# A change to a kernel

A Trainium2 kernel in Tile. Each change is traced through the code before it is run; then its result is given, and at the end why.

## The inputs

From the reference program:

~~~python
D_MODEL = 1024
BATCH = 1
SEQ = 512
DEPTH = 1
DEC_BATCH = 1
DEC_SEQ = 64
PAST_LEN = 512
CHUNK = 64
D_A = D_MODEL
D_B = D_MODEL
CONV_A_WIDTH = 3
CONV_B_WIDTH = 31
D_FF = 2816
D_IN = 3 * D_A + 2 * D_B + 2 * D_MODEL
EPS = 1e-6
kernel_name = "hybrid_streaming_conv_encoder_step"
_drawn_inputs = setup_inputs
def setup_inputs(seed: int = 0) -> dict:
    key = jax.random.key(seed)
    k = jax.random.split(key, 24)
    f32 = jnp.float32
    def nrm(kk, shape, scale):
        return jax.random.normal(kk, shape, f32) * scale
    def gain(kk, shape):
        return 1.0 + 0.02 * jax.random.normal(kk, shape, f32)
    L = DEPTH
    return {
        "x_prompt": nrm(k[0], (BATCH, SEQ, D_MODEL), 1.0),
        "x_sample": nrm(k[1], (DEC_BATCH, DEC_SEQ, D_MODEL), 1.0),
        "cache_conv_a": nrm(k[2], (L, DEC_BATCH, CONV_A_WIDTH - 1, D_A), 1.0),
        "cache_conv_b": nrm(k[3], (L, DEC_BATCH, CONV_B_WIDTH - 1, D_B), 1.0),
        "ffn1_norm": gain(k[4], (L, D_MODEL)),
        "ffn1_w_gate_up": nrm(k[5], (L, D_MODEL, 2 * D_FF), D_MODEL ** -0.5),
        "ffn1_w_down": nrm(k[6], (L, D_FF, D_MODEL), D_FF ** -0.5),
        "mix_norm": gain(k[7], (L, D_MODEL)),
        "w_in": nrm(k[8], (L, D_MODEL, D_IN), D_MODEL ** -0.5),
        "conv_a_w": nrm(k[9], (L, CONV_A_WIDTH, D_A), CONV_A_WIDTH ** -0.5),
        "conv_b_w": nrm(k[10], (L, CONV_B_WIDTH, D_B), CONV_B_WIDTH ** -0.5),
        "conv_b_bias": nrm(k[11], (L, D_B), 0.02),
        "conv_b_ln_g": gain(k[12], (L, D_B)),
        "conv_b_ln_b": nrm(k[13], (L, D_B), 0.02),
        "w_a_out": nrm(k[14], (L, D_A, D_MODEL), D_A ** -0.5),
        "w_b_out": nrm(k[15], (L, D_B, D_MODEL), D_B ** -0.5),
        "w_out": nrm(k[16], (L, D_MODEL, D_MODEL), D_MODEL ** -0.5),
        "ffn2_norm": gain(k[17], (L, D_MODEL)),
        "ffn2_w_gate_up": nrm(k[18], (L, D_MODEL, 2 * D_FF), D_MODEL ** -0.5),
        "ffn2_w_down": nrm(k[19], (L, D_FF, D_MODEL), D_FF ** -0.5),
        "final_norm": gain(k[20], (D_MODEL,)),
    }
def setup_inputs(seed=0):
    import zlib
    import numpy as np
    out = dict(_drawn_inputs(seed))
    spreads = {}
    factors = {'ffn1_norm': 4.79,
     'conv_b_bias': 5.01,
     'conv_b_ln_g': 46.387,
     'conv_b_ln_b': 45.075,
     'ffn2_norm': 8.0,
     'final_norm': 8.704,
     'cache_conv_a': 5.662}
    for name, (base, spread) in spreads.items():
        noise = np.random.default_rng([zlib.crc32(name.encode()), seed]).standard_normal(out[name].shape)
        drawn = base * np.exp(spread * noise) if base else spread * noise
        out[name] = __import__('jax').numpy.asarray(drawn.astype(out[name].dtype))
    for name, factor in factors.items():
        out[name] = (out[name] * factor).astype(out[name].dtype)
    return out
~~~

## The kernel

This version passes the check below.

~~~python
from contextlib import ExitStack, contextmanager
import concourse.bass as bass
import concourse.tile as tile
from concourse import mybir
from concourse._compat import with_exitstack
F32 = mybir.dt.float32
F32R = mybir.dt.float32r
I32 = mybir.dt.int32
AF = mybir.ActivationFunctionType
ALU = mybir.AluOpType
P = 128
D = 1024
KT = D // P
DFF = 2816
FT = DFF // P
SEQ = 512
DSEQ = 64
T = SEQ + DSEQ
H = T // 2
EPS = 1e-6
WA, WB = 3, 31
HA, HB = WA - 1, WB - 1
LA = HA + SEQ + HA + DSEQ
LB = HB + SEQ + HB + DSEQ
R_N1, R_NM, R_N2, R_NF = 0, 1, 2, 3
R_CA = 4
R_CB = R_CA + WA
R_BIAS = R_CB + WB
R_LG, R_LB = R_BIAS + 1, R_BIAS + 2
R_HA = R_LB + 1
R_HB = R_HA + HA
NPAR = R_HB + HB
NHIST = 2 * HB + 2 * HA
GROUPS = (range(0, FT // 2), range(FT // 2, FT))
LATE = range(4, KT)
@with_exitstack
def tile_encoder_step(
    ctx: ExitStack,
    tc: tile.TileContext,
    x, params, ffn1_gu, ffn1_dn, w_in, w_a_out, w_b_out, w_out, ffn2_gu, ffn2_dn,
    y, hist,
):
    nc = tc.nc
    cpool = ctx.enter_context(tc.tile_pool(name="cpool", bufs=1))
    wraw = ctx.enter_context(tc.tile_pool(name="wraw", bufs=3))
    wsp = ctx.enter_context(tc.tile_pool(name="wsp", bufs=3))
    act = ctx.enter_context(tc.tile_pool(name="act", bufs=49))
    tmp = ctx.enter_context(tc.tile_pool(name="tmp", bufs=3))
    rpool = ctx.enter_context(tc.tile_pool(name="rpool", bufs=1))
    mmps = ctx.enter_context(tc.tile_pool(name="mmps", bufs=3, space=bass.MemoryType.PSUM))
    auxps = ctx.enter_context(tc.tile_pool(name="auxps", bufs=2, space=bass.MemoryType.PSUM))
    uid = [0]
    def nm(s):
        uid[0] += 1
        return f"{s}_{uid[0]}"
    def atile(dt=F32, n=T):
        return act.tile([P, LB], dt, tag="act", name=nm("act"))[:, :n]
    def ttile():
        return tmp.tile([P, T], F32, tag="tmp", name=nm("tmp"))
    def psum2():
        return mmps.tile([P, 2, 512], F32, tag="mm", name=nm("mm"))
    def halves(ap):
        return ap.rearrange("p (s n) -> p s n", s=2)
    def half(ap, s):
        return ap[:, s * H : (s + 1) * H]
    @contextmanager
    def background():
        at = tc.cur_priority
        tc.cur_priority = at + 1_000_000
        yield
        tc.cur_priority = at
    ones = cpool.tile([P, P], F32, tag="ones", name="ones")
    nc.gpsimd.memset(ones, 1.0)
    prm = cpool.tile([P, KT, NPAR], F32, tag="prm", name="prm")
    nc.scalar.dma_start(prm, params.rearrange("p (j r) -> p j r", j=KT))
    hst = cpool.tile([P, KT, NHIST], F32, tag="hst", name="hst")
    X = [cpool.tile([P, T], F32, tag=f"x{j}", name=f"x{j}") for j in range(KT)]
    def par(j, r, n=1):
        return prm[:, j, r : r + n]
    class Stream:
        def __init__(self, ahead):
            self.src, self.ready, self.ahead, self.done = [], {}, ahead, 0
        def add(self, w, row0, k, col0, eng="dve", kept=False):
            ap = w[0, row0 : row0 + k * P, col0 : col0 + P].rearrange("(k p) n -> p k n", p=P)
            self.src.append((ap, k, eng, kept))
            return len(self.src) - 1
        def prep(self):
            n = self.done
            self.done += 1
            ap, k, eng, kept = self.src[n]
            raw = wraw.tile([P, KT, P], F32, tag="raw", name=nm("raw"))[:, :k, :]
            nc.sync.dma_start(raw, ap)
            if kept:
                hi, lo = (atile(F32R, k * P).rearrange("p (k n) -> p k n", n=P) for _ in range(2))
            else:
                hi, lo = (
                    wsp.tile([P, KT, P], F32R, tag=t, name=nm(t))[:, :k, :] for t in ("whi", "wlo")
                )
            nc.scalar.copy(hi, raw)
            e = nc.gpsimd if eng == "pool" else nc.vector
            e.tensor_tensor(lo, raw, hi.bitcast(F32), op=ALU.subtract)
            self.ready[n] = (hi, lo)
        def get(self, n):
            while self.done < min(len(self.src), n + 1 + self.ahead):
                self.prep()
            return self.ready.pop(n)
    ws = Stream(2)
    plan = {}
    def plan_tile(name, w, row0, ks, col0, **how):
        plan[name] = []
        for k in ks:
            plan[name].append(ws.add(w, row0, k, col0, **how))
            row0 += k * P
    FIRST = [("f1", "g", 0), ("f1", "u", 0), ("f1", "g", 1)]
    def gu_col(part, i):
        return i * P + (DFF if part == "u" else 0)
    def plan_ffn(f, gu, dn):
        for g, grp in enumerate(GROUPS):
            for i in grp:
                for part in "gu":
                    if (f, part, i) not in plan:
                        plan_tile((f, part, i), gu, 0, (KT,), gu_col(part, i))
            for j in range(KT):
                kept = f == "f2" and g == 1 and j in LATE
                plan_tile(
                    (f, "d", g, j), dn, grp[0] * P, (4, 4, 3) if kept else (6, 5), j * P, kept=kept
                )
    for name in FIRST:
        plan[name] = []
    for c in range(2):
        for name in FIRST:
            plan[name].append(ws.add(ffn1_gu, c * 4 * P, 4, gu_col(*name[1:]), kept=True))
    plan_ffn("f1", ffn1_gu, ffn1_dn)
    for j in range(KT):
        for b in (4, 3):
            plan_tile(("p", b, j), w_in, 0, (KT,), b * D + j * P)
    for j in range(KT):
        for b in (1, 2, 0):
            plan_tile(("p", b, j), w_in, 0, (KT,), b * D + j * P, eng="pool")
    for j in range(KT):
        plan_tile(("p", 5, j), w_in, 0, (KT,), 5 * D + j * P, eng="pool")
        plan_tile(("ya", j), w_a_out, 0, (KT,), j * P, eng="pool")
    for j in range(KT):
        plan_tile(("p", 6, j), w_in, 0, (KT,), 6 * D + j * P, eng="pool")
    for j in range(KT):
        plan_tile(("yb", j), w_b_out, 0, (KT,), j * P)
    for j in range(KT):
        plan_tile(("o", j), w_out, 0, (KT,), j * P)
    plan_ffn("f2", ffn2_gu, ffn2_dn)
    def mm(ps, w, kk, xs, first, last, parts=(0, 1)):
        (whi, wlo), (xh, xl) = w, xs
        for n, (a, b) in enumerate(((whi, xh), (whi, xl), (wlo, xh))):
            for s in parts:
                nc.tensor.matmul(
                    ps[:, s, :H], a[:, kk, :], half(b, s),
                    start=first and n == 0, stop=last and n == 2,
                )
    def chunks(name):
        got = []
        for n in plan[name]:
            w = ws.get(n)
            got += [(w, kk) for kk in range(ws.src[n][1])]
        return got
    early = {}
    def product(name, xs):
        if name in early:
            return early.pop(name)[:, :, :H]
        ps = psum2()
        k = 0
        for n in plan[name]:
            w = ws.get(n)
            for kk in range(ws.src[n][1]):
                mm(ps, w, kk, xs[k], k == 0, k == len(xs) - 1)
                k += 1
        return ps[:, :, :H]
    def split(v):
        hi, lo = atile(F32R), atile(F32R)
        nc.scalar.copy(hi, v)
        nc.vector.tensor_tensor(lo, v, hi.bitcast(F32), op=ALU.subtract)
        return hi, lo
    def split_scaled(v, g):
        hi, lo = atile(F32R), atile(F32R)
        nc.scalar.activation(hi, v, AF.Copy, scale=g)
        nc.vector.scalar_tensor_tensor(lo, v, g, hi.bitcast(F32), op0=ALU.mult, op1=ALU.subtract)
        return hi, lo
    class Sum:
        def __init__(self):
            self.acc = rpool.tile([P, T], F32, tag="acc", name=nm("acc"), bufs=2)
            self.n, self.last = 0, None
        def out(self):
            self.n += 1
            if self.n == 1:
                return self.acc
            self.last = ttile()
            return self.last
        def add(self, e):
            if 1 < self.n < KT:
                e.tensor_tensor(self.acc, self.acc, self.last, op=ALU.add)
        def square(self, v, e=None):
            nc.scalar.activation(self.out(), v, AF.Square)
            self.add(e or nc.gpsimd)
        def total(self, s):
            p = auxps.tile([P, 512], F32, tag="aux", name=nm("aux"))[:, :H]
            nc.tensor.matmul(p, ones, half(self.acc, s), start=True, stop=False)
            nc.tensor.matmul(p, ones, half(self.last, s), start=False, stop=True)
            return p
    def rsqrt(out, a, scr):
        nc.vector.tensor_scalar(
            out.bitcast(I32), a.bitcast(I32), -0.5, 1597463007.0, op0=ALU.mult, op1=ALU.add
        )
        for _ in range(3):
            nc.vector.scalar_tensor_tensor(scr, out, -0.5, out, op0=ALU.mult, op1=ALU.mult)
            nc.vector.tensor_tensor(scr, scr, a, op=ALU.mult)
            nc.vector.scalar_tensor_tensor(out, scr, 1.5, out, op0=ALU.add, op1=ALU.mult)
    def rstd(total, parts=(0, 1)):
        a = rpool.tile([P, T], F32, tag="ra", name=nm("ra"))
        r = rpool.tile([P, T], F32, tag="r", name=nm("r"), bufs=2)
        for s in parts:
            nc.vector.tensor_scalar(
                half(a, s), total.total(s), 1.0 / D, EPS, op0=ALU.mult, op1=ALU.add
            )
        span = slice(parts[0] * H, (parts[-1] + 1) * H)
        rsqrt(r[:, span], a[:, span], ttile()[:, span])
        return r
    ss = Sum()
    xg = []
    for j in range(KT):
        nc.sync.dma_start(X[j], x[j * P : (j + 1) * P, :])
        if j < 2 * len(FIRST):
            ws.prep()
        xg.append(split_scaled(X[j], par(j, R_N1)))
    for j in range(KT):
        ss.square(X[j])
    first = {name: psum2() for name in FIRST}
    firstw = {name: [ws.ready.pop(n) for n in plan[name]] for name in FIRST}
    for k in range(KT):
        for name in FIRST:
            mm(first[name], firstw[name][k // 4], k % 4, xg[k], k == 0, k == KT - 1)
    early.update(first)
    def update(j, ps):
        nc.vector.scalar_tensor_tensor(halves(X[j]), ps, 0.5, halves(X[j]), op0=ALU.mult, op1=ALU.add)
    def ffn(f, xg, sums, finish):
        R = None
        for g, grp in enumerate(GROUPS):
            hs = []
            for i in grp:
                t = ttile()
                ps = product((f, "g", i), xg)
                if R is None:
                    R = rstd(sums)
                nc.vector.tensor_tensor(halves(t), ps, halves(R), op=ALU.mult)
                nc.scalar.activation(t, t, AF.Silu)
                nc.gpsimd.tensor_tensor(t, t, R, op=ALU.mult)
                ps = product((f, "u", i), xg)
                nc.vector.tensor_tensor(halves(t), ps, halves(t), op=ALU.mult)
                hs.append(split(t))
            if g == 0:
                for j in range(KT):
                    update(j, product((f, "d", g, j), hs))
            else:
                finish(hs)
    def finish1(hs):
        for j in range(KT):
            update(j, product(("f1", "d", 1, j), hs))
            nxg.append(split_scaled(X[j], par(j, R_NM)))
            nss.square(X[j])
    nss, nxg = Sum(), []
    ffn("f1", xg, ss, finish1)
    ss, xg = nss, nxg
    def gated(name, xs, t, dst, h):
        ps = product(name, xs)
        for d0, s, n0, n in ((h, 0, 0, H), (h + H, 1, 0, SEQ - H), (2 * h + SEQ, 1, SEQ - H, DSEQ)):
            nc.vector.tensor_tensor(
                dst[:, d0 : d0 + n], ps[:, s, n0 : n0 + n], t[:, s * H + n0 : s * H + n0 + n],
                op=ALU.mult,
            )
    def history(dst, h, j, r_h, col):
        nc.gpsimd.memset(dst[:, :h], 0.0)
        nc.gpsimd.tensor_copy(dst[:, h + SEQ : 2 * h + SEQ], par(j, r_h, h))
    def keep_history(src, h, length, j, col):
        nc.gpsimd.tensor_copy(hst[:, j, col : col + h], src[:, SEQ : SEQ + h])
        nc.gpsimd.tensor_copy(hst[:, j, col + h : col + 2 * h], src[:, length - h : length])
    lnsum = Sum()
    R = None
    C = []
    for j in range(KT):
        t = ttile()
        ps = product(("p", 4, j), xg)
        if R is None:
            R = rstd(ss)
        nc.vector.tensor_tensor(halves(t), ps, halves(R), op=ALU.mult)
        nc.scalar.activation(t, t, AF.Sigmoid)
        nc.gpsimd.tensor_tensor(t, t, R, op=ALU.mult)
        G = atile(F32, LB)
        history(G, HB, j, R_HB, 0)
        gated(("p", 3, j), xg, t, G, HB)
        keep_history(G, HB, LB, j, 0)
        with background():
            N = LB - HB
            w = atile(F32, N)
            nc.vector.tensor_scalar(
                w, G[:, 0:N], par(j, R_CB), par(j, R_BIAS), op0=ALU.mult, op1=ALU.add
            )
            for k in range(1, WB - 1):
                nc.vector.scalar_tensor_tensor(
                    w, G[:, k : k + N], par(j, R_CB + k), w, op0=ALU.mult, op1=ALU.add
                )
            k = WB - 1
            c = atile()
            for o, i, n in ((0, 0, SEQ), (SEQ, HB + SEQ, DSEQ)):
                nc.vector.scalar_tensor_tensor(
                    c[:, o : o + n], G[:, i + k : i + k + n], par(j, R_CB + k), w[:, i : i + n],
                    op0=ALU.mult, op1=ALU.add,
                )
            nc.gpsimd.tensor_copy(lnsum.out(), c)
            lnsum.add(nc.gpsimd)
        C.append(c)
    AB = []
    for j in range(KT):
        t = ttile()
        ps = product(("p", 1, j), xg)
        nc.vector.tensor_tensor(halves(t), ps, halves(R), op=ALU.mult)
        nc.gpsimd.tensor_tensor(t, t, R, op=ALU.mult)
        G = atile(F32, LA)
        history(G, HA, j, R_HA, 2 * HB)
        gated(("p", 2, j), xg, t, G, HA)
        keep_history(G, HA, LA, j, 2 * HB)
        N = LA - HA
        w = atile(F32, N)
        nc.scalar.activation(w, G[:, 0:N], AF.Copy, scale=par(j, R_CA))
        for k in range(1, WA):
            nc.vector.scalar_tensor_tensor(
                w, G[:, k : k + N], par(j, R_CA + k), w, op0=ALU.mult, op1=ALU.add
            )
        a = ttile()
        for o, i, n in ((0, 0, SEQ), (SEQ, HA + SEQ, DSEQ)):
            nc.gpsimd.tensor_tensor(a[:, o : o + n], w[:, i : i + n], R[:, o : o + n], op=ALU.mult)
        ps = product(("p", 0, j), xg)
        nc.vector.tensor_tensor(halves(a), ps, halves(a), op=ALU.mult)
        AB.append(split(a))
    nc.scalar.dma_start(hist.rearrange("(j p) n -> p j n", p=P), hst)
    M = []
    for j in range(KT):
        t = ttile()
        ps = product(("p", 5, j), xg)
        nc.vector.tensor_tensor(halves(t), ps, halves(R), op=ALU.mult)
        nc.scalar.activation(t, t, AF.Sigmoid)
        ps = product(("ya", j), AB)
        m = atile()
        nc.vector.tensor_tensor(halves(m), ps, halves(t), op=ALU.mult)
        M.append(m)
    SGB = []
    for j in range(KT):
        sg = atile()
        ps = product(("p", 6, j), xg)
        nc.vector.tensor_tensor(halves(sg), ps, halves(R), op=ALU.mult)
        nc.scalar.activation(sg, sg, AF.Sigmoid)
        SGB.append(sg)
    mu = rpool.tile([P, T], F32, tag="ra", name="mu")
    for s in range(2):
        nc.scalar.mul(half(mu, s), lnsum.total(s), 1.0 / D)
    var = Sum()
    for j in range(KT):
        nc.vector.tensor_tensor(C[j], C[j], mu, op=ALU.subtract)
        var.square(C[j], nc.vector if j % 2 else nc.gpsimd)
    RL = rstd(var)
    BA = []
    for j in range(KT):
        nc.vector.tensor_tensor(C[j], C[j], RL, op=ALU.mult)
        t = ttile()
        nc.scalar.activation(t, C[j], AF.Sigmoid, scale=par(j, R_LG), bias=par(j, R_LB))
        nc.vector.tensor_scalar(C[j], C[j], par(j, R_LG), par(j, R_LB), op0=ALU.mult, op1=ALU.add)
        nc.vector.tensor_tensor(t, t, C[j], op=ALU.mult)
        BA.append(split(t))
    MS = []
    for j in range(KT):
        ps = product(("yb", j), BA)
        nc.vector.tensor_tensor(halves(SGB[j]), ps, halves(SGB[j]), op=ALU.mult)
        nc.vector.tensor_tensor(M[j], M[j], SGB[j], op=ALU.add)
        MS.append(split(M[j]))
    ss = Sum()
    xg = []
    for j in range(KT):
        ps = product(("o", j), MS)
        nc.vector.tensor_tensor(halves(X[j]), ps, halves(X[j]), op=ALU.add)
        xg.append(split_scaled(X[j], par(j, R_N2)))
        ss.square(X[j])
    def finish2(hs):
        fsum = Sum()
        for j in range(LATE[0]):
            update(j, product(("f2", "d", 1, j), hs))
            fsum.square(X[j])
        late = {}
        ydst = y.rearrange("(q a p) t -> q p a t", a=2, p=P)
        for s in range(2):
            fsum.n = LATE[0]
            for j in LATE:
                if s == 0:
                    late[j] = chunks(("f2", "d", 1, j))
                ps = psum2()
                for k, (w, kk) in enumerate(late[j]):
                    mm(ps, w, kk, hs[k], k == 0, k == len(hs) - 1, parts=(s,))
                xj = half(X[j], s)
                nc.vector.scalar_tensor_tensor(xj, ps[:, s, :H], 0.5, xj, op0=ALU.mult, op1=ALU.add)
                sq = half(fsum.out(), s)
                nc.scalar.activation(sq, xj, AF.Square)
                if j < KT - 1:
                    nc.gpsimd.tensor_tensor(half(fsum.acc, s), half(fsum.acc, s), sq, op=ALU.add)
            ys = []
            for q in range(KT // 2):
                yt = atile()
                for a in range(2):
                    nc.scalar.activation(
                        half(yt, a), half(X[2 * q + a], s), AF.Copy, scale=par(2 * q + a, R_NF)
                    )
                ys.append(yt)
            RF = half(rstd(fsum, (s,)), s)
            for q, yt in enumerate(ys):
                e = nc.gpsimd if q == 1 else nc.vector
                for a in range(2):
                    e.tensor_tensor(half(yt, a), half(yt, a), RF, op=ALU.mult)
                d = nc.scalar if q % 2 else nc.sync
                d.dma_start(ydst[q, :, :, s * H : (s + 1) * H], halves(yt))
    ffn("f2", xg, ss, finish2)
_WEIGHTS = [
    'ffn1_w_gate_up', 'ffn1_w_down', 'w_in', 'w_a_out', 'w_b_out', 'w_out', 'ffn2_w_gate_up',
    'ffn2_w_down',
]
def kernel(**inputs):
    import numpy as _np
    import concourse.bacc as _bacc
    import concourse.tile as _tile
    from concourse import mybir as _mybir
    from concourse.bass_utils import run_bass_kernel_spmd as _run
    def rows(name):
        return _np.asarray(inputs[name]).reshape(-1, D)
    x = _np.ascontiguousarray(_np.concatenate([rows('x_prompt'), rows('x_sample')]).T)
    params = _np.concatenate([rows(n) for n in (
        'ffn1_norm', 'mix_norm', 'ffn2_norm', 'final_norm', 'conv_a_w', 'conv_b_w', 'conv_b_bias',
        'conv_b_ln_g', 'conv_b_ln_b', 'cache_conv_a', 'cache_conv_b')])
    params = _np.ascontiguousarray(
        params.reshape(NPAR, KT, P).transpose(2, 1, 0)).reshape(P, KT * NPAR)
    nc = _bacc.Bacc("TRN2", target_bir_lowering=False, num_devices=1)
    arrays, args = {}, []
    given = {'x': x, 'params': params}
    given.update((n, _np.ascontiguousarray(inputs[n])) for n in _WEIGHTS)
    for name, a in given.items():
        arrays[f"in_{name}_dram"] = a
        args.append(nc.dram_tensor(f"in_{name}_dram", a.shape, _mybir.dt.from_np(a.dtype), kind="ExternalInput").ap())
    for name, shape in (("y", (D, T)), ("hist", (D, NHIST))):
        args.append(nc.dram_tensor(f"out_{name}_dram", shape, F32, kind="ExternalOutput").ap())
    with _tile.TileContext(nc) as tc:
        tile_encoder_step(tc, *args)
    r = _run(nc, [arrays], core_ids=[0]).results[0]
    y = _np.ascontiguousarray(r["out_y_dram"].T)
    hist = _np.ascontiguousarray(r["out_hist_dram"].T)[None, None]
    b, a = 2 * HB, 2 * HB + HA
    return (
        y[None, :SEQ], y[None, SEQ:],
        hist[:, :, b:a], hist[:, :, :HB], hist[:, :, a:], hist[:, :, HB:b],
    )
~~~

## The check

Each version is built for the chip and then run in the instruction-level simulator with its race detector on. The run must end, and the outputs must be finite and agree with the reference within bounds. A version can fail by a data race, a semaphore race, a deadlock, NaN or inf, wrong values, a read of memory that it has not written, or a refusal by the build. The simulator fills memory that was never written with NaN and refuses most reads of bytes that still belong to an earlier tile. Tile gives a tile its slot at its first write; tiles of one tag take their slots in the order in which the code first writes them, while other ready work may be reordered; a deadlock over slots is found when the kernel is built.

## Change 1, to the kernel above

~~~diff
--- before.py
+++ after.py
@@ -32,7 +32,7 @@
 NPAR = R_HB + HB
 NHIST = 2 * HB + 2 * HA
 GROUPS = (range(0, FT // 2), range(FT // 2, FT))
-LATE = range(4, KT)
+LATE = range(5, KT)
 @with_exitstack
 def tile_encoder_step(
     ctx: ExitStack,
@@ -44,8 +44,9 @@
     cpool = ctx.enter_context(tc.tile_pool(name="cpool", bufs=1))
     wraw = ctx.enter_context(tc.tile_pool(name="wraw", bufs=3))
     wsp = ctx.enter_context(tc.tile_pool(name="wsp", bufs=3))
-    act = ctx.enter_context(tc.tile_pool(name="act", bufs=49))
-    tmp = ctx.enter_context(tc.tile_pool(name="tmp", bufs=3))
+    act = ctx.enter_context(tc.tile_pool(name="act", bufs=42))
+    conv = ctx.enter_context(tc.tile_pool(name="conv", bufs=KT))
+    tmp = ctx.enter_context(tc.tile_pool(name="tmp", bufs=4))
     rpool = ctx.enter_context(tc.tile_pool(name="rpool", bufs=1))
     mmps = ctx.enter_context(tc.tile_pool(name="mmps", bufs=3, space=bass.MemoryType.PSUM))
     auxps = ctx.enter_context(tc.tile_pool(name="auxps", bufs=2, space=bass.MemoryType.PSUM))
@@ -55,6 +56,8 @@
         return f"{s}_{uid[0]}"
     def atile(dt=F32, n=T):
         return act.tile([P, LB], dt, tag="act", name=nm("act"))[:, :n]
+    def ctile():
+        return conv.tile([P, T], F32, tag="c", name=nm("c"))
     def ttile():
         return tmp.tile([P, T], F32, tag="tmp", name=nm("tmp"))
     def psum2():
@@ -199,6 +202,14 @@
         def square(self, v, e=None):
             nc.scalar.activation(self.out(), v, AF.Square)
             self.add(e or nc.gpsimd)
+        def plain(self, v):
+            self.n += 1
+            if self.n == 1:
+                nc.gpsimd.tensor_copy(self.acc, v)
+            elif self.n < KT:
+                nc.gpsimd.tensor_tensor(self.acc, self.acc, v, op=ALU.add)
+            else:
+                self.last = v
         def total(self, s):
             p = auxps.tile([P, 512], F32, tag="aux", name=nm("aux"))[:, :H]
             nc.tensor.matmul(p, ones, half(self.acc, s), start=True, stop=False)
@@ -213,7 +224,7 @@
             nc.vector.tensor_tensor(scr, scr, a, op=ALU.mult)
             nc.vector.scalar_tensor_tensor(out, scr, 1.5, out, op0=ALU.add, op1=ALU.mult)
     def rstd(total, parts=(0, 1)):
-        a = rpool.tile([P, T], F32, tag="ra", name=nm("ra"))
+        a = ttile()
         r = rpool.tile([P, T], F32, tag="r", name=nm("r"), bufs=2)
         for s in parts:
             nc.vector.tensor_scalar(
@@ -230,7 +241,7 @@
             ws.prep()
         xg.append(split_scaled(X[j], par(j, R_N1)))
     for j in range(KT):
-        ss.square(X[j])
+        ss.square(X[j], nc.vector)
     first = {name: psum2() for name in FIRST}
     firstw = {name: [ws.ready.pop(n) for n in plan[name]] for name in FIRST}
     for k in range(KT):
@@ -297,23 +308,23 @@
         keep_history(G, HB, LB, j, 0)
         with background():
             N = LB - HB
-            w = atile(F32, N)
-            nc.vector.tensor_scalar(
-                w, G[:, 0:N], par(j, R_CB), par(j, R_BIAS), op0=ALU.mult, op1=ALU.add
-            )
-            for k in range(1, WB - 1):
-                nc.vector.scalar_tensor_tensor(
-                    w, G[:, k : k + N], par(j, R_CB + k), w, op0=ALU.mult, op1=ALU.add
+            w = [
+                conv.tile([P, LB], F32, tag="w", name=nm("w"), bufs=2)[:, :N] for _ in range(2)
+            ]
+            for k in range(WB):
+                wk, gk, tap = w[k % 2], G[:, k : k + N], par(j, R_CB + k)
+                if k == 0:
+                    nc.vector.tensor_scalar(wk, gk, tap, par(j, R_BIAS), op0=ALU.mult, op1=ALU.add)
+                elif k == 1:
+                    nc.vector.tensor_scalar(wk, gk, tap, None, op0=ALU.mult)
+                else:
+                    nc.vector.scalar_tensor_tensor(wk, gk, tap, wk, op0=ALU.mult, op1=ALU.add)
+            c = ctile()
+            for o, i, n in ((0, 0, SEQ), (SEQ, HB + SEQ, DSEQ)):
+                nc.vector.tensor_tensor(
+                    c[:, o : o + n], w[0][:, i : i + n], w[1][:, i : i + n], op=ALU.add
                 )
-            k = WB - 1
-            c = atile()
-            for o, i, n in ((0, 0, SEQ), (SEQ, HB + SEQ, DSEQ)):
-                nc.vector.scalar_tensor_tensor(
-                    c[:, o : o + n], G[:, i + k : i + k + n], par(j, R_CB + k), w[:, i : i + n],
-                    op0=ALU.mult, op1=ALU.add,
-                )
-            nc.gpsimd.tensor_copy(lnsum.out(), c)
-            lnsum.add(nc.gpsimd)
+            lnsum.plain(c)
         C.append(c)
     AB = []
     for j in range(KT):
@@ -356,7 +367,7 @@
         nc.vector.tensor_tensor(halves(sg), ps, halves(R), op=ALU.mult)
         nc.scalar.activation(sg, sg, AF.Sigmoid)
         SGB.append(sg)
-    mu = rpool.tile([P, T], F32, tag="ra", name="mu")
+    mu = ttile()
     for s in range(2):
         nc.scalar.mul(half(mu, s), lnsum.total(s), 1.0 / D)
     var = Sum()
~~~

### Trace

1. Hunks in order.
 - `LATE = range(5, KT)`: three late column tiles; touches the kept plan, `fsum.n` and both loops of `finish2`.
 - Pools: `act` 49 to 42 slots, new `conv` pool, `tmp` 3 to 4.
 - `ctile()`: [P, 576] in tag "c", 8 slots.
 - `Sum.plain`: accumulates without a tmp copy; `last` becomes the caller's tile.
 - `rstd`: `a` moves from tag "ra" to tag "tmp".
 - First squares: adds move to VectorE.
 - Convolution: two accumulators in tag "w" (2 slots), even and odd taps, joined into `c`.
 - `mu`: moves from "ra" to "tmp".

2. Is there room? Per partition, `LB` = 636 gives 2544 B, padded to 2560; T gives 2304. `NPAR` = 73.
 - cpool: 512 + 2336 + 2048 + 8·2304 = 23328.
 - wraw 12288; wsp 6·4096 = 24576.
 - act 42·2560 = 107520.
 - conv 8·2304 + 2·2560 = 23552.
 - tmp 9216; rpool (acc 2, r 2) 9216.
 - Sum 209696. The Trainium skill's SBUF page leaves about 208 KiB usable, so about 3,100 B remain. PSUM is unchanged: three two-bank tiles plus two one-bank tiles, 8 banks.

3. Do 42 act slots carry the first phases? Six kept chunks make 12 tiles and `xg` 16: 28. In ffn1, `xg` 16 and 11 pairs in `hs` make 38; the 12 kept tiles are read only by the opening matmuls, which need no further act slot. Group 1's `hs` waits for group 0's down products, which need only tiles already written. `finish1` holds 22 and writes 16 more, after the old `xg` has had its last reader: 38.

4. Middle phases. In the AB loop at j = 7: `xg` 16, AB pairs 14, one G, one w, then 2 more, beside as many as 8 conv inputs G still waiting for background work. That can reach 42 or briefly want more. Can the wait become a cycle? A conv input is released by its taps and `keep_history`; the taps need tag "w" and tag "c", neither of which any foreground tile uses, and `plain` takes no tmp slot. The background chain therefore runs without an act slot, and releases G. M phase: 16 + 16 + 8 = 40, same escape. SGB: 16 + 8 + 8 = 32 once AB is read. For yb at j: 16 BA + 2(8−j) + 2j + 2 = 34. `xg` for ffn2: MS 16 + 16 = 32.

5. Last phase. ffn2 group 1 has 11 k-tiles, and late chunks (4, 4, 3) for j = 5, 6, 7 make 9 chunks, 18 tiles. With `hs` 22 that is 40. The look-ahead of 2 starts them at j = 4, when the last up product is already coded and `xg` needs nothing further. Then `ys` wants four tiles against 2 free slots. Does yt for q = 2 wait for ever? The q = 0 tile is freed by its multiply and its DMA; those need RF, which comes from `rstd(fsum, (0,))`: PE, VectorE, tmp and r, with no act tile and no dependence on q = 2. Other ready work may pass the blocked activation. Also, the s = 1 matmuls do not read `ys` and free kept weights. The earlier 49 slots met the same shape with 22 + 24 + 4 = 50, one over, which resolves the discrepancy; now the overshoot is two, and every release still lies outside the blocked tile.

6. Is the late count right? `fsum.square` runs for j = 0..4, n = 1..5. Then `fsum.n = LATE[0]` = 5 for each s; out() gives n = 6, 7, 8. j = 5 and 6 are added to `acc`, j = 7 remains in `last`. The eight squares are counted once in each half.

7. tmp with 4 slots. `rstd` uses `last`, `a` and `scr` in turn: at most two live at once. In ffn, `t = ttile()` precedes `rstd`, but its first write follows, so it takes the place after `scr`. `mu` is first written by `nc.scalar.mul(half(mu, s), ...)`; then squares rotate through three others while `mu` stays until C[7] is subtracted. Before the final `rstd`, `mu` has no reader left: last, a, scr. Could `mu` block the conv it waits on? Conv uses no tmp tile now, so no. In `finish2`, `rstd(fsum, (0,))` writes and reads only `span` of `a` and `scr`, 0..287, so the unwritten half is not touched; s = 1 uses 288..575 likewise.

8. `plain`: n = 1 copies c0 to `acc`; n = 2..7 add; n = 8 sets `last = c7`. `lnsum.total(s)` reads `acc` and c7 before `C[7]` is altered by `tensor_tensor(C[j], C[j], mu, ...)` in code order. That write also depends on `mu`, which derives from both totals, so the order is forced by data. The operand is F32 in SBUF with F32 `ones`, legal for PE. `acc` slots: ss, nss, lnsum, var, the second ss and fsum alternate, and each reused slot's reader is an earlier rstd or total.

9. Convolution by hand, N = 606. k = 0: w[0] = G·tap0 + bias. k = 1: w[1] = G·tap1, written in full by `tensor_scalar` with second scalar None; one operation with a [P,1] scalar, a legal VectorE form. k = 2 adds into w[0], k = 3 into w[1]; k = 15 into w[1]; k = 30 reads G[30:636], the tile's end, into w[0]. Sixteen even and fifteen odd taps make 31. The join reads 0:512 and 542:606, both inside 606, and fills c 0:512 and 512:576. G is complete: 0:30 and 542:572 from history, 30:318, 318:542 and 572:636 from `gated`. For j + 1, w[0] waits for the join of j, which needs only a "c" slot; eight exist for eight tiles. Only the rounding order changes.

10. Same-engine read after write on VectorE: the Trainium skill says program order alone is not safe there without a semaphore. These are tracked tile accesses, so each dependent pair gets its wait; alternating w tiles leaves no untracked alias. Moving the first squares' adds to VectorE keeps operands in SBUF, start partition 0 on both.

11. Weighing. The riskiest new access is the first write of `ys` with 40 act slots held. It closes on `RF = half(rstd(fsum, (s,)), s)` and the yt DMAs, which need no act slot. Second is the space total, about 3,100 B inside the limit. No step leads to a failure, so the forecast is that it passes, with slot deadlock as the residual risk.

Verdict before the run: it passes the check (chance of passing: 87 in 100).

### Result

The version passed the check.

## Why change 1 passed

A near version deadlocked:

~~~text
DeadlockException: Deadlock detected!
Tile act_1290_13172 (needed by I-13174, InstTensorCopy from kernel.py::102) is waiting for a slot of tag 'act' of pool 'act' (bufs=38); all of that tag's slots are held by act_1123_11533, act_1124_11534, act_1134_11652, act_1135_11653, act_1145_11771, act_1146_11772, act_1156_11890, act_1157_11891, act_1167_12009, act_1168_12010, act_1178_12128, act_1179_12129, act_1189_12247, act_1190_12248, act_1200_12366, act_1201_12367, act_1211_12485, act_1212_12486, act_1222_12604, act_1223_12605, act_1233_12723, act_1234_12724, act_1261_12978, act_1262_12979, act_1264_13020, act_1265_13021, act_1268_130 [cut]
[cut]
~~~

From that version to this one (the hunks that bear on the fault; 4 others are left out):

~~~diff
--- before.py
+++ after.py
@@ -33,5 +33,5 @@
 NHIST = 2 * HB + 2 * HA
 GROUPS = (range(0, FT // 2), range(FT // 2, FT))
-LATE = range(4, KT)
+LATE = range(5, KT)
 @with_exitstack
 def tile_encoder_step(
@@ -45,7 +45,7 @@
     wraw = ctx.enter_context(tc.tile_pool(name="wraw", bufs=3))
     wsp = ctx.enter_context(tc.tile_pool(name="wsp", bufs=3))
-    act = ctx.enter_context(tc.tile_pool(name="act", bufs=38))
+    act = ctx.enter_context(tc.tile_pool(name="act", bufs=42))
     conv = ctx.enter_context(tc.tile_pool(name="conv", bufs=KT))
-    tmp = ctx.enter_context(tc.tile_pool(name="tmp", bufs=3))
+    tmp = ctx.enter_context(tc.tile_pool(name="tmp", bufs=4))
     rpool = ctx.enter_context(tc.tile_pool(name="rpool", bufs=1))
     mmps = ctx.enter_context(tc.tile_pool(name="mmps", bufs=3, space=bass.MemoryType.PSUM))
~~~

The tightest place is the `act` tag in `finish2`. The `s` loop keeps every late weight in `late[j]` until its `s == 1` matmuls. Those write new `psum2()` tiles, whose first writes come, by the stated rule for one tag, after the `s == 0` tile of j = 7.

`hs` takes 11 · 2 = 22 slots. `LATE = range(5, KT)` with chunks (4, 4, 3) adds 3 · 3 · 2 = 18, so 40 of `bufs=42`. The four `ys` tiles would make 44, but q = 0 and q = 1 are released by their multiplies and DMAs. Those need RF, which takes no act slot.

The near version had `LATE = range(4, KT)` and 38 slots: 22 + 4 · 3 · 2 = 46. Its message lists 11 pairs from `act_1123` to `act_1234`, spaced 11 names apart, which fits `hs`. The pairs from `act_1261` on fit kept weights. The 16 remaining slots hold eight chunks, so `act_1290` is likely `hi` of the ninth, written by `nc.scalar.copy(hi, raw)`. The list is cut, so this chunk number is likely, not printed. Only hunks 1 and 2 alter this count; either one alone is not run.

The rule comes from the code's tile lifetimes and the stated slot order.

The trace in hindsight. Step 5 decided it: "With `hs` 22 that is 40" is right, and so are 50 against 49 and 44 against 42. It never says why the weight tiles of j = 5 and 6 must be held until j = 7 starts: the `s == 1` products come behind the first write of the `s == 0` PSUM tile of j = 7. Step 11 ranks `ys` first, while the near message stops at what is likely a kept weight.

Step 3 is loose in "Group 1's `hs` waits for group 0's down products": 42 − 38 leaves 4 `act` slots, so the first two pairs need no slot freed by those products. They follow them through the first-write order of the PSUM tag, and the third pair is the first to wait for an `act` slot.

The byte sum of 209696, the 31 taps and the square counts recount correctly. The pass settles space and slots at build, and the simulator's values; nothing was run on a chip.

To carry over. When a slot count is cut for tiles kept across two passes of a loop, add all tiles alive until the second pass and check whether that pass can begin, given the first-write order of its PSUM tag, before any of them must be freed.
